# A change to a kernel

A Trainium2 kernel in raw Bass. Each change is traced through the code before it is run; then its result is given, and at the end why.

## The inputs

From the reference program:

~~~python
D_MODEL = 1024
BATCH = 1
SEQ = 1024
DEPTH = 1
DEC_BATCH = 1
DEC_SEQ = 512
PAST_LEN = 128
HEAD_DIM = 64
DIFF_HEADS = 4
DIFF_QK_DIM = HEAD_DIM
DIFF_V_DIM = 2 * HEAD_DIM
GQA_HEADS = 8
GQA_KV_HEADS = 2
GQA_GROUP = GQA_HEADS // GQA_KV_HEADS
DIFF_WIDTH = DIFF_HEADS * DIFF_V_DIM
GQA_WIDTH = GQA_HEADS * HEAD_DIM
MIX_WIDTH = DIFF_WIDTH + GQA_WIDTH
COL_SIZES = (DIFF_HEADS * 2 * DIFF_QK_DIM,
             DIFF_HEADS * 2 * DIFF_QK_DIM,
             DIFF_HEADS * DIFF_V_DIM,
             GQA_HEADS * HEAD_DIM,
             GQA_KV_HEADS * HEAD_DIM,
             GQA_KV_HEADS * HEAD_DIM)
IN_COLS = sum(COL_SIZES)
SPLITS = [int(v) for v in np.cumsum(COL_SIZES)[:-1]]
ROPE_THETA = 500000.0
PARTIAL_ROPE_DIM = HEAD_DIM // 4
AXIAL_THETA = 10000.0
GRID_W = 64
Q_BLOCK = 128
N_MEM = 256
XATTN_HEADS = 4
XATTN_HEAD_DIM = D_MODEL // XATTN_HEADS
D_FF = 2816
CONV_WIDTH = 3
EPS = 1e-6
kernel_name = "hybrid_diff_gqa2d_memxattn_convffn_encoder"
def setup_inputs(seed: int = 0) -> dict:
    key = jax.random.key(seed)
    ks = jax.random.split(key, 26)
    f32 = jnp.float32
    def nrm(k, shape, scale):
        return jax.random.normal(k, shape, f32) * scale
    def gain(k, shape):
        return 1.0 + 0.02 * jax.random.normal(k, shape, f32)
    L = DEPTH
    return {
        "x_prompt": nrm(ks[0], (BATCH, SEQ, D_MODEL), 1.0),
        "x_sample": nrm(ks[1], (DEC_BATCH, DEC_SEQ, D_MODEL), 1.0),
        "mem_prompt": nrm(ks[2], (BATCH, N_MEM, D_MODEL), 1.0),
        "mem_sample": nrm(ks[3], (DEC_BATCH, N_MEM, D_MODEL), 1.0),
        "norm_mix_g": gain(ks[4], (L, D_MODEL)),
        "w_in": nrm(ks[5], (L, D_MODEL, IN_COLS), D_MODEL ** -0.5),
        "lambda_q1": nrm(ks[6], (L, DIFF_QK_DIM), 0.1),
        "lambda_k1": nrm(ks[7], (L, DIFF_QK_DIM), 0.1),
        "lambda_q2": nrm(ks[8], (L, DIFF_QK_DIM), 0.1),
        "lambda_k2": nrm(ks[9], (L, DIFF_QK_DIM), 0.1),
        "diff_subln_g": gain(ks[10], (L, DIFF_V_DIM)),
        "gqa_q_norm_g": gain(ks[11], (L, HEAD_DIM)),
        "gqa_k_norm_g": gain(ks[12], (L, HEAD_DIM)),
        "w_out": nrm(ks[13], (L, MIX_WIDTH, D_MODEL), MIX_WIDTH ** -0.5),
        "norm_xattn_g": gain(ks[14], (L, D_MODEL)),
        "norm_mem_g": gain(ks[15], (L, D_MODEL)),
        "w_xq": nrm(ks[16], (L, D_MODEL, D_MODEL), D_MODEL ** -0.5),
        "w_xkv": nrm(ks[17], (L, D_MODEL, 2 * D_MODEL), D_MODEL ** -0.5),
        "w_xo": nrm(ks[18], (L, D_MODEL, D_MODEL), D_MODEL ** -0.5),
        "norm_ffn_g": gain(ks[19], (L, D_MODEL)),
        "w_up": nrm(ks[20], (L, D_MODEL, 2 * D_FF), D_MODEL ** -0.5),
        "conv_w": nrm(ks[21], (L, CONV_WIDTH, 2 * D_FF), 0.5),
        "conv_b": nrm(ks[22], (L, 2 * D_FF), 0.02),
        "w_down": nrm(ks[23], (L, D_FF, D_MODEL), D_FF ** -0.5),
        "final_norm_g": gain(ks[24], (D_MODEL,)),
    }
def setup_inputs(seed=0):
    import zlib
    import numpy as np
    out = dict(_drawn_inputs(seed))
    spreads = {}
    factors = {'norm_mix_g': 2.926,
     'lambda_q1': 3.896,
     'lambda_k2': 8.0,
     'diff_subln_g': 4.718,
     'gqa_q_norm_g': 8.0,
     'gqa_k_norm_g': 8.0,
     'norm_xattn_g': 8.0,
     'norm_mem_g': 8.0,
     'norm_ffn_g': 5.308,
     'conv_b': 4.883,
     'final_norm_g': 2.858}
    for name, (base, spread) in spreads.items():
        noise = np.random.default_rng([zlib.crc32(name.encode()), seed]).standard_normal(out[name].shape)
        drawn = base * np.exp(spread * noise) if base else spread * noise
        out[name] = __import__('jax').numpy.asarray(drawn.astype(out[name].dtype))
    for name, factor in factors.items():
        out[name] = (out[name] * factor).astype(out[name].dtype)
    return out
~~~

## The kernel

This version passes the check below. Parts that the changes do not touch are left out, as marked.

~~~python
import itertools
import math
from collections import deque, namedtuple
from contextlib import ExitStack
import numpy as np
import concourse.bass as bass
from concourse import mybir
F32 = mybir.dt.float32
F32R = mybir.dt.float32r
ALU = mybir.AluOpType
ACT = mybir.ActivationFunctionType
AX = mybir.AxisListType
P = 128
D = 1024
KT = D // P
SEQS = (1024, 512)
TOK = sum(SEQS)
NT = TOK // P
SEGS = [(0, 1024), (1024, 512)]
N_MEM = 256
MEM_TOK = 2 * N_MEM
MT = MEM_TOK // P
HD = 64
DIFF_HEADS = 4
GQA_HEADS = 8
GQA_GROUPS = 2
X_HEADS = 4
# ... lines 28 to 30 left out
BANK = 512
# ... lines 32 to 55 left out
UNITS = [("diff", n) for n in range(DIFF_HEADS)] + [("gqa", n) for n in range(GQA_GROUPS)]
NU = len(UNITS)
PT = SEQS[0] // P
HSLOTS, PSLOTS, COLS = 3, 6, 16
NAT = 5 * P
RAWS = 3
PARTS = 4 * X_HEADS
EARLY, FIRST_ACC = 4, 6
Done = namedtuple("Done", "roped turned scored exped split_p mixed merged stored values weights tiles first last kept")
Pair = namedtuple("Pair", "no unit diff seg head row t0 keys chunks score turn tile start length")
def unit_pairs():
    length = {"diff": (17.0, 8.6), "gqa": (7.4, 4.3)}
    pairs, now, score, turn, tile = [], 150.0, 0, 0, 0
    bounds = []
    for u, (kind, _) in enumerate(UNITS):
        diff = kind == "diff"
        begin = now
        for seg, (t0, S) in enumerate(SEGS):
            for head in range(1 if diff else 4):
                for q in range(0, S // P, 2):
                    step = length[kind][seg] * (0.87 if u == NU - 1 else 1.0)
# ... lines 77 to 83 left out
HOP = {"PE": 0.4, "DVE": 0.08, "ACT": 0.08, "POOL": 0.1}
OVERLAP = {"PE": 0.0, "DVE": 0.08, "ACT": 0.1, "POOL": 0.03}
RING = {"turn": "lo", "qk_turn": "qk_lo", "sumsq": "sub_mean", "spread": "finish"}
PATIENCE = {"PE": 0.03, "DVE": 0.23, "ACT": 0.36, "POOL": 0.23, "SP": 0.0}
SHIFT = {
    "dl": {"coef": -20.2, "combine": 6, "eps_r": 29.7, "exp": 3.9, "finish": 8.6, "hi": 7.7, "inverse": -50.1, "lo": 9, "max":
          19.8, "mix": 5.2, "out": 11.2, "score": 1.3, "spread": -12.7, "store": 5.4, "sub_mean": 2, "sub_rstd": 11, "sumsq":
          -72.3, "turn": -0.5},
    "ds": {"coef": -18.7, "combine": -16.4, "eps_r": -16.7, "exp": -3.3, "finish": -31.2, "hi": -6.7, "inverse": 43.7, "lo": 8.4,
# ... lines 93 to 105 left out
    if kind in ("proj", "nat", "qk_turn", "qk_hi", "qk_lo", "v_split", "rope", "head_mean", "head_rstd", "head_norm", "turn_round", "rope_add"):
# ... lines 107 to 112 left out
        self.after = {}
    def put(self, engine, due, takes, kind, what, *after):
        rank = due + self.shift.get(stage_of(kind, what), {}).get(kind, 0.0) if self.shift else due
        self.steps[engine].setdefault(kind, []).append((due, rank, takes, what))
        self.after[kind, what] = (engine, [o for o in after if o])
# ... lines 118 to 169 left out
def plan(pairs, bounds):
    steps = Plan(RING, PATIENCE, OVERLAP, HOP, SHIFT)
    put = steps.put
# ... lines 173 to 178 left out
        h, part = i // 4, i % 4
# ... lines 180 to 214 left out
    for i in range(NU * NT):
# ... lines 216 to 224 left out
        for s in range(4):
            slices = [("w_split", (u, 2 * s)), ("w_split", (u, 2 * s + 1))] if t == 0 else []
            if s:
                bank = ("proj", (i, s - 1))
            elif 0 < i <= NT:
                bank = ("nat", (i - 2,)) if i >= 2 else ("mem_row_out", ())
            else:
                bank = ("nat", (i - 1,)) if i else None
# ... lines 233 to 236 left out
        done = begin + 3 * gap + 1.1
# ... lines 238 to 249 left out
        else:
            first = i == DIFF_HEADS * NT
# ... lines 252 to 277 left out
    for p in pairs:
# ... lines 279 to 282 left out
        tiles = p.unit * NT + (PT if long else NT) - 1
# ... lines 284 to 289 left out
                put("PE", b, by_seg(0.46, 0.23), "score", (p, n, qt, 0), ("qk_lo", (tiles,)), olds[0], *early)
# ... lines 291 to 298 left out
                    put("PE", b, by_seg(0.91, 0.46), "score", (p, n, qt, 0), slot, ("qk_lo", (tiles,)))
# ... lines 300 to 316 left out
        first = max(ready + 0.2, free)
        free = first + space * p.chunks + 1.05
        whole = ("combine", (p, p.score + 3)) if p.diff else ("scale", (p, p.score + 1))
        merged = ("out", (prev,)) if prev else None
# ... lines 321 to 329 left out
        if p.diff:
# ... lines 331 to 333 left out
            put("PE", b + 1.0, 0.3, "sumsq", (p,), ("out", (p,)))
            put("DVE", b + 1.6, 0.15, "sub_mean", (p,), ("sumsq", (p,)), ("eps_r", (p,)))
            put("POOL", b + 2.0, 0.7, "sub_rstd", (p,), ("sub_mean", (p,)), ("spread", (pairs[p.no - 2],)) if p.no >= 2 else None)
            put("PE", b + 2.9, 0.22, "spread", (p,), ("sub_rstd", (p,)))
# ... lines 338 to 342 left out
    begin = bounds[NU - 1][0]
    before = [p for p in pairs if p.unit == NU - 2][-1]
    for k in range(KT):
        put("SP", begin + 2 + 3 * k, 0.5, "out_load", (k,), ("proj", (NU * NT - 1, 3)),
            ("mix", (before, before.chunks - 1)))
        for part in range(2):
            put("POOL", begin + 12 + 11 * k + 5 * part, 1.8, "out_split", (k, part), ("out_load", (k,)))
    whole = [p for p in pairs if p.unit == NU - 1 and p.seg == 0][-1]
    for t in range(EARLY):
        put("SP", whole.start + 14 + 3.5 * t, 0.5, "mix_load", (t,), ("store", (whole,)))
        put("POOL", pairs[-3].start + 4 * t - 1.5, 1.1, "mix_add", (t,), ("mix_load", (t,)))
        put("ACT", pairs[-3].start + 4 * t, 1.06, "mix_hi", (t,), ("mix_add", (t,)))
        put("DVE", pairs[-3].start + 4 * t + 1.2, 1.23, "mix_lo", (t,), ("mix_hi", (t,)))
    last = pairs[-1]
    for k in range(FIRST_ACC):
# ... lines 358 to 363 stand in the diff
    order = plan(pairs, bounds)
    ring, entries = {}, []
    for _, kind, what in order["PE"]:
        if kind in RING:
            key = (kind, what[0] if kind == "qk_turn" else what[0].no, what[1] if kind == "turn" else 0)
# ... lines 369 to 372 left out
    last_unit = [p for p in pairs if p.unit == NU - 1]
    with ExitStack() as ctx:
# ... lines 375 to 394 left out
        nat = sb("nat", [P, 2, NAT])
        mixed, sq = sb("mixed", [P, 2, 2 * P]), sb("sq", [P, 2 * P])
# ... lines 397 to 421 left out
        ps_s = ctx.enter_context(nc.psum_tensor("t_scores", [P, 2, 1024], F32))
        ps_t = ctx.enter_context(nc.psum_tensor("t_turn", [P, 2, BANK], F32))
        ps_p = ctx.enter_context(nc.psum_tensor("t_proj", [P, BANK], F32))
        ps_o = ctx.enter_context(nc.psum_tensor("t_acc", [P, BANK], F32))
# ... lines 426 to 436 left out
        value_stored, key_stored = [sem(f"value_stored{s}") for s in range(2)], [sem(f"key_stored{s}") for s in range(2)]
# ... lines 438 to 441 left out
        proj_done, nat_filled = sem("proj_done"), sem("nat_filled")
        head_step, head_mean_done, head_rstd_done, head_normed = sem("head_step"), sem("head_mean_done"), sem("head_rstd_done"), sem("head_normed")
        pool_step, roped, v_split = sem("pool_step"), sem("roped"), sem("v_split")
# ... lines 445 to 447 left out
        turned, pthi_done, ptlo_done, mix_done = sem("turned"), sem("pthi_done"), sem("ptlo_done"), sem("mix_done")
# ... lines 449 to 453 left out
        out_loaded, out_split, tile_hi, tile_split, tile_loaded = [sem(f"out_loaded{k}") for k in range(2)], sem("out_split"), sem("tile_hi"), sem("tile_split"), [sem(f"tile_loaded{t}") for t in range(2)]
# ... lines 455 to 482 left out
        def _(sp):
            sp.dma_start(gain_cols[:, :, :], a["gain_cols"]).then_inc(gains_loaded, 16)
            for _, kind, what in order["SP"]:
# ... lines 486 to 502 left out
                elif kind == "value_store":
                    h, o = what
                    sp.wait_ge(value_out, 4 * h + o + 1)
                    sp.dma_start(value_scratch[o * P:(o + 1) * P, h * X_HD:(h + 1) * X_HD],
                                 value_res[:, o % 2, :]).then_inc(value_stored[o % 2], 16)
# ... lines 508 to 512 left out
                elif kind == "row_load":
# ... lines 514 to 516 left out
                    sp.dma_start(x_nat[:, j % 2, :], a["mem_rows"][j] if j < MT else x_rows(j - MT)).then_inc(rows_loaded[j % 2], 16)
# ... lines 518 to 533 left out
                elif kind == "axial_load":
                    sp.wait_ge(roped, DIFF_HEADS * NT)
                    for e in range(2):
                        sp.wait_ge(key_stored[e], 16 * X_HEADS)
# ... lines 538 to 544 left out
                elif kind == "store":
                    p, = what
                    unit = UNITS[p.unit][1]
                    if p.diff:
                        sp.wait_ge(finished, p.no + 1)
                        sp.dma_start(mix_scratch[unit * P:(unit + 1) * P, p.row:p.row + 2 * P],
                                     mixed[:, p.no % 2, :]).then_inc(mixed_stored[p.no % 2], 16)
                    elif p.no < n_pairs - 1:
                        sp.wait_ge(copied, p.no + 1)
                        sp.dma_start(head_rows(p), mixed[:, p.no % 2, :]).then_inc(mixed_stored[p.no % 2], 16)
                elif kind == "out_load":
                    k, = what
                    if k == 0:
                        sp.wait_ge(proj_done, 4 * NU * NT)
# ... lines 559 to 562 left out
                elif kind == "mix_load":
# ... lines 564 to 572 left out
                    sp.dma_start(f32(h_hi[0][:, HK:KT, cols]), turned_mix[:, KT:KT + HK, cols]).then_inc(tile_loaded[t % 2], 16)
        @block.gpsimd
        def _(pool):
            nc.gpsimd.memset(ones[:, :], 1.0).then_inc(consts_made, 1)
            steps = 0
            for _, kind, what in order["POOL"]:
# ... lines 579 to 618 left out
                elif kind == "v_split":
# ... lines 620 to 634 left out
                    lo = v_lo[:, u % 2, t, :] if diff else v_hi[:, u % 2, t, HD:P]
# ... lines 636 to 642 left out
                elif kind == "rope":
# ... lines 644 to 647 left out
                    if UNITS[u][0] == "diff":
                        pool.wait_ge(nat_filled, i + 1)
                        if i:
                            pool.wait_ge(roped, i)
# ... lines 652 to 660 left out
                        nc.gpsimd.tensor_tensor(x, rot_a[:, 0:4, 0:16], rot_b[:, 0:4, 0:16], ALU.add).then_inc(roped, 1)
# ... lines 662 to 668 left out
                elif kind == "turn_round":
# ... lines 670 to 672 left out
                    pool.wait_ge(roped, i)
# ... lines 674 to 682 left out
                elif kind == "rope_add":
# ... lines 684 to 688 left out
                    nc.gpsimd.tensor_tensor(both, *(r[:, 4:5, :].to_broadcast([P, 2, HD]) for r in (rot_a, rot_b)),
                                            ALU.add).then_inc(roped, 1)
# ... lines 691 to 713 left out
        def _(pe):
# ... lines 715 to 720 left out
            for _, kind, what in order["PE"]:
# ... lines 722 to 749 left out
                elif kind == "mem_row":
                    pe.wait_ge(rstd_done, MT)
# ... lines 752 to 754 left out
                elif kind == "proj":
                    i, s = what
                    u = i // NT
                    if s == 0:
# ... lines 759 to 764 left out
                        elif 2 <= i < NT:
                            pe.wait_ge(nat_filled, i - 1)
                        elif i >= NT:
                            pe.wait_ge(nat_filled, i)
# ... lines 769 to 776 left out
                elif kind == "qk_turn":
                    i, = what
                    pe.wait_ge(roped, i + 1)
# ... lines 780 to 788 left out
                elif kind == "score":
# ... lines 790 to 792 left out
                    if n == 0 and m == 0:
                        pe.wait_ge(key_out, 2 * X_HEADS)
                        pe.wait_ge(value_out, MT * X_HEADS)
# ... lines 796 to 800 left out
                    bank = lambda z, c: ps_s[:, z % 2, c * BANK:(c + 1) * BANK]
# ... lines 802 to 815 left out
                elif kind == "turn":
# ... lines 817 to 828 left out
                    ins.then_inc(turned, 1)
                elif kind == "mix":
# ... lines 831 to 833 left out
                    if c == 0:
# ... lines 835 to 837 left out
                        else:
                            pe.wait_ge(nat_filled, NT)
                    for kk in range(2):
# ... lines 841 to 844 left out
                        for j, (l, r) in enumerate(trio):
                            ins = nc.tensor.matmul(ps_o[:, 0:2 * P], l, r, start=(c == 0 and kk == 0 and j == 0),
                                                   stop=(c == p.chunks - 1 and kk == 1 and j == len(trio) - 1))
                    ins.then_inc(mix_done, 1)
                elif kind == "first_acc":
                    k, c = what
                    if k == 0 and c == 0:
                        pe.wait_ge(tile_split, 1)
                        pe.wait_ge(out_split, 2 * KT)
                        pe.wait_ge(exp_done, pairs[-1].score + 1)
                    cols = slice(c * BANK, (c + 1) * BANK)
# ... lines 856 to 861 stand in the diff
                        pe.wait_ge(consts_made, 1)
                    pe.wait_ge(sq_done, p.no + 1)
                    slot = ring_slot("sumsq", p.no)
                    for qt in range(2):
                        ins = nc.tensor.matmul(ps_t[:, slot, qt:qt + 1], sq[:, qt * P:(qt + 1) * P], ones[:, 0:1],
# ... lines 867 to 877 left out
        def _(act):
            act.wait_ge(made, 3)
            nc.scalar.activation(rstd[:, 0:8], half[:, :], ACT.Exp)
            for _, kind, what in order["ACT"]:
# ... lines 882 to 903 left out
                elif kind == "mem_row_out":
                    act.wait_ge(row_spread, 1)
                    nc.scalar.copy(mem_row[:, :], ps_o[:, :]).then_inc(row_ready, 1)
                elif kind == "value_out":
# ... lines 908 to 912 left out
                    if v >= 2:
                        act.wait_ge(value_stored[v % 2], 16 * (v // 2))
                    nc.scalar.activation(value_res[:, v % 2, :], value_bank(o), ACT.Copy, scale=rstd[:, o:o + 1]).then_inc(value_out, 1)
                elif kind == "nat":
                    i, = what
                    act.wait_ge(proj_done, 4 * i + 4)
                    if i < NT:
                        act.wait_ge(rstd_done, MT + i + 1)
# ... lines 921 to 925 left out
                    if UNITS[i // NT][0] == "diff":
                        nc.scalar.activation(x[:, 0:3 * P], proj_bank(i), ACT.Copy, scale=r).then_inc(nat_filled, 1)
                    else:
                        nc.scalar.activation(x[:, 0:5 * HD], ps_p[:, 0:5 * HD], ACT.Copy, scale=r)
                        nc.scalar.activation(x[:, 6 * HD:7 * HD], ps_p[:, 5 * HD:6 * HD], ACT.Copy, scale=r).then_inc(nat_filled, 1)
# ... lines 931 to 955 left out
                elif kind == "hi":
                    p, c = what
                    n, slot = p.turn + c, ring["turn", p.no, c] % 2
                    act.wait_ge(turned, n + 1)
# ... lines 960 to 962 left out
                elif kind == "out":
# ... lines 964 to 967 left out
                    nc.scalar.copy(mixed[:, p.no % 2, :], ps_o[:, 0:2 * P]).then_inc(copied, 1)
                    if p.diff:
# ... lines 970 to 972 left out
                        nc.scalar.activation(sq[:, :], mixed[:, p.no % 2, :], ACT.Square).then_inc(sq_done, 1)
                elif kind == "mix_hi":
# ... lines 975 to 977 left out
                    nc.scalar.copy(h_hi[0][:, :, cols], h_raw[0][:, :, cols]).then_inc(tile_hi, 1)
# ... lines 979 to 982 left out
        def _(dve):
            steps = 0
            for _, kind, what in order["DVE"]:
# ... lines 986 to 1001 left out
                elif kind == "mean":
                    j, = what
                    dve.wait_ge(squared, j + 1)
                    nc.vector.tensor_scalar(mean_sq[:, j:j + 1], mean_sq[:, j:j + 1], EPS, None, ALU.add).then_inc(mean_done, 1)
# ... lines 1006 to 1019 left out
                elif kind == "head_mean":
                    i, = what
                    dve.wait_ge(nat_filled, i + 1)
                    if i > DIFF_HEADS * NT:
                        dve.wait_ge(roped, i)
                    else:
                        dve.wait_ge(roped, DIFF_HEADS * NT)
# ... lines 1027 to 1031 left out
                    nc.vector.tensor_reduce(vstat[:, i % 2, 0:5], s, AX.X, ALU.add).then_inc(head_step, 1)
                    steps += 1
                    dve.wait_ge(head_step, steps)
                    nc.vector.tensor_scalar(vstat[:, i % 2, 0:5], vstat[:, i % 2, 0:5], 1.0 / HD, EPS, ALU.mult,
                                            ALU.add).then_inc(head_mean_done, 1)
# ... lines 1037 to 1076 left out
                elif kind == "combine":
# ... lines 1078 to 1080 left out
                    nc.vector.scalar_tensor_tensor(p1, p2, coef[:, n % COLS:n % COLS + 1], p1, ALU.mult, ALU.add).then_inc(combined, 1)
# ... lines 1082 to 1087 left out
                elif kind == "sub_mean":
# ... lines 1089 to 1092 left out
                    nc.vector.scalar_tensor_tensor(ms[:, p.no % 2, :], ps_t[:, slot, 0:2], 1.0 / P, eps_r[:, p.no % 2, :],
                                                   ALU.mult, ALU.add).then_inc(sub_mean_done, 1)
                elif kind == "finish":
# ... lines 1096 to 1098 left out
                    nc.vector.scalar_tensor_tensor(mixed[:, p.no % 2, :], mixed[:, p.no % 2, :], sub_gain[:, 1:2],
                                                   ps_t[:, slot, 0:2 * P], ALU.mult, ALU.mult).then_inc(finished, 1)
                elif kind == "mix_lo":
# ... lines 1102 to 1104 left out
                    nc.vector.tensor_tensor(h_lo[0][:, :, cols], h_raw[0][:, :, cols], f32(h_hi[0][:, :, cols]),
                                            ALU.subtract).then_inc(tile_split, 1)
                if kind == "mean" and what[0] == MT + 2:
# ... lines 1108 to 1112 left out
                    nc.vector.tensor_reduce(lam[:, 0:2], pairs_in[:, :, 0, :], AX.X, ALU.add).then_inc(lam_step, 1)
# ... lines 1114 to 1117 left out
                elif kind == "mean" and what[0] == MT + 5:
                    dve.wait_ge(lam_exp, 1)
                    nc.vector.tensor_tensor(lam[:, 1:2], lam[:, 3:4], lam[:, 2:3], ALU.subtract).then_inc(lam_step, 1)
                    dve.wait_ge(lam_step, 5)
                    nc.vector.tensor_scalar(lam[:, 0:1], lam[:, 1:2], -LAMBDA_INIT, None, ALU.add).then_inc(lam_step, 1)
                    dve.wait_ge(lam_step, 6)
        n_scores = pairs[-1].score + 2
        done = Done((roped, NU * NT), (turned, pairs[-1].turn + pairs[-1].chunks), (score_done, n_scores), (exp_done, n_scores),
                    (ptlo_done, pairs[-1].turn + pairs[-1].chunks), (mix_done, pairs[-1].turn + pairs[-1].chunks),
                    (copied, n_pairs), [(m, 16 * (n_pairs // 2)) for m in mixed_stored],
                    [(v, 16 * MT * X_HEADS // 2) for v in value_stored], (out_split, 2 * KT), tile_split, ps_s[:, 0, :],
                    (head_rows(pairs[-1]), mixed[:, (n_pairs - 1) % 2, :], mixed_stored[(n_pairs - 1) % 2]), [])
        done.kept.extend([z[0] for z in (*done[:7], *done.stored, *done.values, done.weights)] + [tile_split])
        return done
CH = TOK // BANK
TPC = BANK // P
EB = X_HD // P
XU = X_HEADS * CH
KB = 1024
FLOOR = 17056
H_AT = [64 * KB, 96 * KB, 128 * KB]
SAMPLE = range(SEQS[0] // P, NT)
XO_TILES = [0, 1, 2, 3, 8, 9, 10, 11, 4, 5, 6, 7]
LAST = FT - 1
# ... lines 1142 to 1189 left out
def rest_plan():
    still = {e: 0.0 for e in ("PE", "DVE", "ACT", "POOL", "SP")}
    steps = Plan({}, still, still, {"PE": 0.4, "DVE": 0.1, "ACT": 0.1, "POOL": 0.12}, {})
    put = steps.put
# ... lines 1194 to 1200 left out
    for t in range(both):
# ... lines 1202 to 1212 left out
        if t >= EARLY:
            old = []
            if xo:
                old = [("o_store", (3 * (X_HEADS - 1) + XO_TILES[j] // TPC, 1)), ("acc", (t - 2, 3)) if j >= 2 else ("q", (XU - 1, 1, 1))]
# ... lines 1217 to 1221 left out
        for part in range(4):
            after = []
            if part == 0:
                after = [("m_lo", (t,))] if t >= EARLY else []
                if t == NT:
                    after += [("q_lo", (XU - 1, 1)), ("y", (t - 2,))]
                elif t == NT + 1:
                    after += [("o_out", (XU - 1, 1))]
                elif t >= 2:
# ... lines 1231 to 1237 stand in the diff
        put("ACT", done + 1.3, 1.25, "square", (t,), ("y", (t,)), ("norm_turn", (t - 2,)) if t >= 2 else None)
        put("DVE", done + 2.7, 0.15, "mean", (t,), ("square", (t,)))
        put("POOL", done + 3.0, 0.55, "rstd", (t,), ("mean", (t,)), ("scale", (t - 2,)) if t >= 2 else None)
        put("DVE", done + 3.7, 1.29, "scale", (t,), ("rstd", (t,)))
        raw = lambda z: z >= NT and XO_TILES[z - NT] < PTILES
        bank = ("h_hi" if raw(t - 2) else "h_lo", (t - 2,)) if t >= 2 else None
        if t == NT:
            bank = ("exp", (XU - 1, 1, 1))
        elif t == NT + 1:
            bank = ("pt_lo", (XU - 1,))
        put("PE", done + 5.4, 0.87, "norm_turn", (t,), ("scale", (t,)), bank if t else ("acc", (1, 3)))
        late = [("pv", (XU - 1, 1))] if t == NT + TPC else []
        put("ACT", done + 6.7, 1.0, "h_hi", (t,), ("norm_turn", (t,)), *late)
        if not raw(t):
            put("DVE", done + 7.8, 1.22, "h_lo", (t,), ("h_hi", (t,)))
    for h in range(X_HEADS):
        u = 3 * h
        b = unit_at(u)
        slot = None
        if h >= 2:
            slot = ("q", (u - 4, 1, 1))
        elif h == 1:
            slot = ("acc", (NT - 1, 3))
        put("SP", 30 if h == 0 else b - 48, 1.0, "wxq_load", (h,), slot)
        for part in range(4):
# ... lines 1263 to 1266 left out
        for part in range(2):
            put("POOL", b - (28 if h else 6) + 2 * part, 1.8, "k_split", (h, part), ("k_load", (h,)))
            put("POOL", b - (24 if h else 2) + 2 * part, 1.8, "v_split", (h, part), ("v_load", (h,)))
    for u in range(XU):
        h, c = u // CH, u % CH
        b = unit_at(u)
        for e in range(EB):
            for part in range(2):
                after = []
                if part == 0:
                    if u == 0:
                        after = [("y", (NT - 2,)), ("wxq_split", (h, 3)), ("h_lo", (TPC - 1,))]
                    else:
                        after = [("q_lo", (u - 1, e)), ("wxq_split", (h, 3)), ("h_lo", (c * TPC + TPC - 1,)) if h == 0 else None]
# ... lines 1281 to 1285 left out
        for g in range(2):
            after = [("q_lo", (u, 1)), ("k_split", (h, 1))] if g == 0 else []
# ... lines 1288 to 1299 left out
        for e in range(EB):
            bank = ("o_out", (u - 1, e)) if u else ("y", (NT - 1,))
# ... lines 1302 to 1308 left out
        for part in range(2):
# ... lines 1310 to 1324 left out
def weight_slots(nc, tag, at, count, shape, step):
    hi = [nc.alloc_sbuf_tensor_at(f"{tag}_hi{k}", shape, F32R, offset=FLOOR + at + step * k) for k in range(count)]
    lo, raw = [[nc.alloc_sbuf_tensor_at(f"{tag}_{z}{k}", shape, d, offset=FLOOR + at + step * k + step // 2) for k in range(count)]
               for z, d in (("lo", F32R), ("raw", F32))]
    return hi, lo, raw
def rest_phase(nc, block, a, key_scratch, value_scratch, mix_scratch, o_scratch, x1, x2, sums, x_rows, y_rows, ident, half,
               wo_hi, wo_lo, h_hi, h_lo, h_raw, sems, done):
    order = rest_plan()
    both = 2 * NT
    with ExitStack() as ctx:
# ... lines 1335 to 1337 left out
        wxq_lo, wxq_raw = [[sb(f"wxq_{z}{s}", [P, KT, X_HD], at * KB, d) for s, at in enumerate((160, 8))] for z, d in (("lo", F32R), ("raw", F32))]
# ... lines 1339 to 1341 left out
        q_hi, q_lo = [[sb(f"q_{z}{s}", [P, EB, BANK], (48 + 8 * s + 4 * n) * KB, F32R) for s in range(2)] for n, z in enumerate(("hi", "lo"))]
        pt_hi, pt_lo = [[sb(f"pt_{z}{s}", [P, 2, BANK], (168 + 8 * s + 4 * n) * KB, F32R) for s in range(2)] for n, z in enumerate(("hi", "lo"))]
# ... lines 1344 to 1363 left out
        sd_lo, sd_raw = [[sb(f"sd_{z}{c}", [P, BANK], (at + 2) * KB, d) for c, at in enumerate(S_SLOTS)] for z, d in (("lo", F32R), ("raw", F32))]
# ... lines 1365 to 1367 left out
        b_hi, b_lo = [{n: sb(f"b_{n}_{z}", [P, HB], int(at + d), F32R) for n, at in s_at.items()} for z, d in (("hi", 0), ("lo", KB))]
# ... lines 1369 to 1377 left out
        wop_lo, wop_raw = [{n: sb(f"{n}_{z}", [P, BANK], (at + 2) * KB, d) for n, at in W_OPERANDS.items()}
                           for z, d in (("lo", F32R), ("raw", F32))]
        wd_hi = [sb(f"wd_hi{c}", [P, BANK], at * KB, F32R) for c, at in enumerate(DOWN_SLOTS)]
        wd_lo, wd_raw = [[sb(f"wd_{z}{c}", [P, BANK], (at + 2) * KB, d) for c, at in enumerate(DOWN_SLOTS)] for z, d in (("lo", F32R), ("raw", F32))]
        we_hi = [sb(f"we_hi{c}", [P, BANK], at * KB, F32R) for c, at in enumerate((0, 4))]
        we_lo, we_raw = [[sb(f"we_{z}{c}", [P, BANK], (at + 2) * KB, d) for c, at in enumerate((0, 4))] for z, d in (("lo", F32R), ("raw", F32))]
# ... lines 1384 to 1386 left out
        g_raw = [sb(f"g_raw{c}", [P, 2 * BANK], at * KB) for c, at in enumerate((196, 200))]
# ... lines 1388 to 1396 left out
        x_p = sb("x_p", [P, PTILES, D], 32 * KB)
        gain_p, junk_p = sb("gain_p", [P, D], 96 * KB), sb("junk_p", [P, D], 100 * KB)
        small = 204 * KB
        def tiny(n, s):
            nonlocal small
            small += (4 * math.prod(s[1:]) + 31) // 32 * 32
            assert FLOOR + small <= 229376
            return sb(n, s, small - (4 * math.prod(s[1:]) + 31) // 32 * 32)
# ... lines 1405 to 1411 stand in the diff
        score_bank = lambda g: bank[:, (4 + g) * BANK:(5 + g) * BANK]
        p_bank = bank[:, 6 * BANK:8 * BANK].rearrange("p (m c) -> p m c", m=2)
        one_bank = lambda b: bank[:, b * BANK:(b + 1) * BANK]
        down_bank = lambda n: one_bank(4 + n % 4)
        tap_of = lambda j, s, i: taps[:, j, s, i:i + 1]
        gain_loaded, taps_loaded = sem("gain_loaded"), sem("taps_loaded")
# ... lines 1418 to 1420 left out
        m_hi_done, m_split, acc_done, y_done = sem("m_hi_done"), sem("m_split"), sem("acc_done"), sem("y_done")
# ... lines 1422 to 1433 left out
        def _(pool):
            pool.wait_ge(*done.mixed)
            pool.wait_ge(*done.merged)
            pool.wait_ge(done.tiles, EARLY)
            for stored in done.stored:
                pool.wait_ge(*stored)
            nc.clear_and_free_semaphores([z for z in sems if z not in done.kept])
# ... lines 1441 to 1505 left out
        def _(sp):
            sp.wait_ge(*done.roped)
            sp.dma_start(gain[:, :], a["norm_xattn_g"][0].partition_broadcast(P)).then_inc(gain_loaded, 16)
            sp.dma_start(taps[:, :, :, :], a["taps"]).then_inc(taps_loaded, 16)
            for _, kind, what in order["SP"]:
                if kind == "x_load":
                    t, = what
                    slot, loaded, stored, turn = x_slot(t)
                    if t < NT:
                        if t >= 4:
                            sp.wait_ge(stored, 16 * (turn - 1))
                            sp.wait_ge(normed_done, t - 3)
                        elif t == 0:
                            sp.wait_ge(*done.turned)
                        elif t == 2:
                            sp.wait_ge(*done.mixed)
                        src = x_rows(t)
                    else:
                        j, tile = t - NT, XO_TILES[t - NT]
                        sp.wait_ge(y_stored_mo[tile % 4], 16 * (tile // 4 + 1))
                        if j >= 3:
                            sp.wait_ge(stored, 16 * (turn - 1))
# ... lines 1528 to 1532 left out
                    if t == 1:
                        rows, last_mixed, last_stored = done.last
                        sp.wait_ge(*done.merged)
                        sp.dma_start(rows, last_mixed).then_inc(last_stored, 16)
                elif kind == "m_load":
                    t, = what
                    if t >= NT:
                        j = t - NT
                        for e in range(EB):
                            sp.wait_ge(o_stored[XO_TILES[j] // TPC][e], 16 * X_HEADS)
# ... lines 1543 to 1547 left out
                    if t == TPC:
                        sp.wait_ge(*done.scored)
                    elif t == 2 * TPC:
                        sp.wait_ge(*done.mixed)
                        sp.wait_ge(*done.turned)
                        for stored in done.stored:
                            sp.wait_ge(*stored)
# ... lines 1555 to 1562 left out
                elif kind == "y_store":
                    t, = what
                    slot, loaded, stored, turn = x_slot(t)
                    sp.wait_ge(y_done, t + 1)
                    tile = t if t < NT else XO_TILES[t - NT]
                    sp.dma_start((x1 if t < NT else x2)[tile * P:(tile + 1) * P, :], slot[:, :]).then_inc(stored, 16)
                elif kind == "wxq_load":
# ... lines 1570 to 1574 left out
                    else:
                        sp.wait_ge(*done.turned)
# ... lines 1577 to 1585 left out
                elif kind == "v_load":
# ... lines 1587 to 1589 left out
                    else:
                        sp.wait_ge(acc_done, 4 * NT)
                        for stored in done.values:
                            sp.wait_ge(*stored)
# ... lines 1594 to 1607 left out
                elif kind == "block_load":
# ... lines 1609 to 1611 left out
                    if z < 2:
                        sp.wait_ge(*done.turned)
# ... lines 1614 to 1796 left out
        def _(pool):
            steps = 0
            for _, kind, what in order["POOL"]:
                if kind == "m_add":
# ... lines 1801 to 1804 left out
                    nc.gpsimd.tensor_tensor(raw[:, HK:KT, :], raw[:, HK:KT, :], f32(hi[:, HK:KT, :]), ALU.add).then_inc(m_added, 1)
# ... lines 1806 to 1811 left out
                elif kind == "wxq_split":
                    h, part = what
                    if h == 0 and part == 0:
                        pool.wait_ge(*done.merged)
                        for stored in done.stored:
                            pool.wait_ge(*stored)
# ... lines 1818 to 1824 left out
                elif kind in ("k_split", "v_split"):
                    h, part = what
                    if kind == "k_split":
                        pool.wait_ge(k_loaded[h % 2], 16 * (h // 2 + 1))
                        hi, lo, raw = (z[h % 2][:, part, :] for z in (k_hi, k_lo, k_raw))
                    else:
                        pool.wait_ge(v_loaded[h % 2], 16 * (h // 2 + 1))
                        hi, lo, raw = (z[h % 2][:, 2 * part:2 * part + 2, :] for z in (v_hi, v_lo, v_raw))
# ... lines 1833 to 1835 left out
                    nc.gpsimd.tensor_tensor(lo, raw, f32(hi), ALU.subtract).then_inc(k_split if kind == "k_split" else v_split, 1)
# ... lines 1837 to 1983 left out
        def _(pe):
            def sample_up(i, s, k):
# ... lines 1986 to 1991 left out
                for j, (l, r) in enumerate(((wh, hh), (wh, hl), (wl, hh))):
# ... lines 1993 to 1995 left out
            for _, kind, what in order["PE"]:
                if kind == "acc":
                    t, part = what
                    if part == 0:
                        if t < EARLY:
                            pe.wait_ge(done.tiles, t + 1)
                        else:
                            pe.wait_ge(m_split, t - EARLY + 1)
# ... lines 2004 to 2009 stand in the diff
                            pe.wait_ge(o_out_done, EB * XU)
                        elif t >= 2:
                            pe.wait_ge(y_done, t - 1)
                    hi, lo, _ = m_tiles(t)
                    onto = t == 0
                    if onto and 2 * part < FIRST_ACC:
                        continue
                    for k in (2 * part, 2 * part + 1):
# ... lines 2018 to 2024 stand in the diff
                                                       stop=(k == KT - 1 and j == 2), skip_group_check=onto)
                    ins.then_inc(acc_done, 1 + FIRST_ACC // 2 if onto else 1)
                elif kind == "norm_turn":
                    t, = what
                    pe.wait_ge(normed_done, t + 1)
                    if t == NT:
                        pe.wait_ge(exp_done, TPC * XU)
                    elif t == NT + 1:
                        pe.wait_ge(pt_split, XU)
                    elif t >= 2:
                        pe.wait_ge(*turn_read(t - 2))
                    else:
                        pe.wait_ge(*(done.merged if t else done.split_p))
# ... lines 2038 to 2040 left out
                elif kind == "q":
                    u, e, part = what
                    h, c = u // CH, u % CH
                    if part == 0:
                        if u:
                            pe.wait_ge(q_split, EB * (u - 1) + e + 1)
                        elif e == 0:
                            pe.wait_ge(y_done, NT - 1)
# ... lines 2049 to 2089 left out
                elif kind == "pv":
                    u, e = what
                    h, c = u // CH, u % CH
                    if e == 0:
                        pe.wait_ge(pt_split, u + 1)
                        pe.wait_ge(v_split, 2 * (h + 1))
                        if u == 0:
                            pe.wait_ge(y_done, NT)
# ... lines 2098 to 2106 left out
                elif kind == "up":
                    s, = what
                    if s == 0:
                        pe.wait_ge(recycled, 1)
                        pe.wait_ge(y_done, both - 1)
# ... lines 2112 to 2153 left out
            def product(i, name, k):
                if k == 0:
                    pe.wait_ge(op_ready, ready_at[name, i])
                    if name == "w11":
                        pe.wait_ge(*((c11_out, i) if i else (y_done, both)))
# ... lines 2159 to 2203 left out
            def end_half(n, closing):
# ... lines 2205 to 2207 left out
                hi, lo, wh, wl = (e_hi, e_lo, we_hi, we_lo) if closing else (f_hi, f_lo, wd_hi, wd_lo)
# ... lines 2209 to 2235 left out
        def _(act):
# ... lines 2237 to 2397 left out
            first, second, whole = slice(0, BANK), slice(BANK, 2 * BANK), slice(0, 2 * BANK)
# ... lines 2399 to 2431 left out
            def w11_out(i):
                act.wait_ge(op_done, done_at(i, "w11"))
                act.wait_ge(*((value_conv, i) if i else (s_split, 2)))
                nc.scalar.copy(value[:, second], one_bank(PRODUCT_BANK["w11"])).then_inc(p1_out, 1)
# ... lines 2436 to 2506 left out
            mid(LAST, 0, second, gate[:, second], late_mid)
# ... lines 2508 to 2512 left out
            for m in range(PTILES):
                for c in range(2):
# ... lines 2515 to 2518 left out
                    nc.scalar.activation(junk_p[:, cols], x_p[:, m, cols], ACT.Square, scale=D ** -0.5,
# ... lines 2520 to 2523 left out
        def _(dve):
            for _, kind, what in order["DVE"]:
                if kind == "m_lo":
                    t, = what
                    dve.wait_ge(m_hi_done, t - EARLY + 1)
                    hi, lo, raw = m_tiles(t)
                    nc.vector.tensor_tensor(lo, raw, f32(hi), ALU.subtract).then_inc(m_split, 1)
                elif kind == "y":
                    t, = what
                    slot, loaded, stored, turn = x_slot(t)
                    dve.wait_ge(acc_done, 4 * (t + 1))
                    dve.wait_ge(loaded, 16 * turn)
                    nc.vector.tensor_tensor(slot[:, :], acc(t), slot[:, :], ALU.add).then_inc(y_done, 1)
                elif kind == "mean":
                    t, = what
                    dve.wait_ge(sumsq_done, t + 1)
                    nc.vector.tensor_scalar(stat[:, t % 2, 0:1], stat[:, t % 2, 0:1], 1.0 / D, EPS, ALU.mult, ALU.add).then_inc(mean_done, 1)
                elif kind == "scale":
                    t, = what
                    if t % NT == 0:
                        dve.wait_ge(gain_loaded, 16 * (t // NT + 1))
# ... lines 2545 to 2547 left out
                elif kind == "h_lo":
                    t, = what
                    dve.wait_ge(h_hi_done, t + 1)
                    hi, lo = h_tiles(t)
                    nc.vector.tensor_tensor(lo, turn_bank(t).rearrange("p (k c) -> p k c", k=KT), f32(hi), ALU.subtract).then_inc(h_done, 1)
# ... lines 2553 to 2594 left out
            def sample_add(i, n):
                t, cols = n % ST, slice(n // ST * BANK, (n // ST + 1) * BANK)
                dve.wait_ge(s_down, S_REST + S_DOWNS * (i - FT + 2) + n + 1)
                nc.vector.tensor_tensor(x_s[t][:, cols], down_bank(n), x_s[t][:, cols], ALU.add).then_inc(s_add, 1)
            def pair_adds(m, p):
# ... lines 2600 to 2602 left out
                for q in range(2):
                    t, cols = 2 * part + q, slice(c * BANK, (c + 1) * BANK)
                    dve.wait_ge(s_down, 2 * n + q + 1)
                    nc.vector.tensor_tensor(x_s[t][:, cols], one_bank((4 if p in ("p7", "p4", "p2") else 6) + q), x_s[t][:, cols],
                                            ALU.add).then_inc(s_add, 1)
# ... lines 2608 to 2689 left out
            def two_shifts(i, s, first, second, done_sem):
# ... lines 2691 to 2704 left out
            def gated_low(i, cols, count):
                dve.wait_ge(part_hi, count)
                hi, lo, raw = (e_hi, e_lo, conv[:, 0, :]) if i == LAST else (f_hi, f_lo, g_raw[0])
                nc.vector.tensor_tensor(lo[:, cols], raw[:, cols], f32(hi[:, cols]), ALU.subtract).then_inc(part_split, 1)
# ... lines 2709 to 2713 left out
            def prompt_add(g):
# ... lines 2715 to 2717 left out
                nc.vector.tensor_tensor(x_p[:, t, cols], down_bank(q), x_p[:, t, cols], ALU.add).then_inc(p_add, 1)
# ... lines 2719 to 2728 left out
            first, second = slice(0, BANK), slice(BANK, 2 * BANK)
            def add_s4(i):
                dve.wait_ge(op_done, done_at(i, "s4"))
                dve.wait_ge(v_done, i + 1)
                nc.vector.tensor_tensor(gate[:, second], one_bank(PRODUCT_BANK["s4"]), gate[:, second], ALU.add).then_inc(c12_done, 1)
# ... lines 2734 to 2877 left out
def build(nc, a):
# ... lines 2879 to 2888 left out
    with ExitStack() as ctx:
        block = ctx.enter_context(nc.Block())
        ident, half, made = make_constants(nc, ctx, block)
        wo_hi, wo_lo, wo_raw = weight_slots(nc, "wo", 0, KT, [P, D], 8 * KB)
        h_hi, h_lo, h_raw = [[nc.alloc_sbuf_tensor_at(f"h_{z}{c}", [P, KT, BANK], d, offset=FLOOR + H_AT[c] + 16 * KB * n)
                              for c in range(CH)] for z, d, n in (("hi", F32R, 0), ("lo", F32R, 1), ("raw", F32, 1))]
        sems = []
        done = trunk_phase(nc, block, made, sems, a, rows_of("x"), key_scratch, value_scratch, split_x, mix_scratch, ident, half, wo_hi, wo_lo, wo_raw,
                           h_hi, h_lo, h_raw)
# ... lines 2898 to 2919 left out
    cols = [[(DQ0 + u * P, P), (DK0 + u * P, P), (DV0 + u * P, P)] for u in range(DIFF_HEADS)]
# ... lines 2921 to 2952 left out
~~~

## The check

Each version is built for the chip and then run in the instruction-level simulator with its race detector on. The run must end, and the outputs must be finite and agree with the reference within bounds. A version can fail by a data race, a semaphore race, a deadlock, NaN or inf, wrong values, a read of memory that it has not written, or a refusal by the build. The simulator fills memory that was never written with NaN and refuses most reads of bytes that still belong to an earlier tile. The race detector takes semaphore waits and drains, with what follows from them, as order. Queue order serves between TensorE's matmuls and transposes, except in the row-tile case below; on another engine it does not order a compute instruction's write after an earlier compute instruction's read, whatever the distance. It also counts as data races, when nothing orders them, two engines on one PSUM bank and 32-partition quadrant, reads included; two matmuls from different row tiles of one tiling mode into one bank and quadrant; and two Pool instructions in which different Q7 cores both read or both write the same 16 partitions, the cores being counted from each operand's start partition. A wait on an engine's compute instruction covers its earlier compute instructions. Most reads of SBUF or PSUM bytes last written under another tensor's name are refused, padding included.

## Change 1, to the kernel above

~~~diff
--- before.py
+++ after.py
@@ -358,6 +358,9 @@
         for c in range(D // BANK):
             put("PE", last.start + 100 + 2 * k + c, 0.66, "first_acc", (k, c), ("mix_lo", (0,)), ("exp", (last, last.score, 0)),
                 ("out_split", (KT - 1, 1)))
+    for k in range(KT):
+        put("PE", last.start - 20 + 8 * k, 0.68, "second_acc", (k,), ("mix_lo", (1,)), ("nat", (NU * NT - 1,)), ("out_split", (k, 1)),
+            ("second_acc", (k - 1,)) if k else None)
     return steps.placed()
 def trunk_phase(nc, block, made, sems, a, x_rows, key_scratch, value_scratch, split_x, mix_scratch, ident, half, wo_hi, wo_lo, wo_raw, h_hi, h_lo, h_raw):
     pairs, bounds = unit_pairs()
@@ -856,6 +859,15 @@
                     hi, lo = h_hi[0][:, k, 0:P], h_lo[0][:, k, 0:P]
                     for j, (l, r) in enumerate(((hi, wo_hi[k]), (hi, wo_lo[k]), (lo, wo_hi[k]))):
                         nc.tensor.matmul(ps_s[:, 0, cols], l, r[:, cols], start=(k == 0 and j == 0), stop=(k == FIRST_ACC - 1 and j == 2))
+                elif kind == "second_acc":
+                    k, = what
+                    if k == 0:
+                        pe.wait_ge(tile_split, 2)
+                        pe.wait_ge(nat_filled, NU * NT)
+                    pe.wait_ge(out_split, 2 * k + 2)
+                    hi, lo = h_hi[0][:, k, P:2 * P], h_lo[0][:, k, P:2 * P]
+                    for j, (l, r) in enumerate(((hi, wo_hi[k]), (hi, wo_lo[k]), (lo, wo_hi[k]))):
+                        nc.tensor.matmul(ps_p[:, :], l, r[:, 0:BANK], start=(k == 0 and j == 0), stop=(k == KT - 1 and j == 2))
                 elif kind == "sumsq":
                     p, = what
                     if p.no == 0:
@@ -1231,7 +1243,7 @@
                     after += [("y", (t - 2,))]
             if t == NT:
                 after += [("wxo_split", (2 * part, 1)), ("wxo_split", (2 * part + 1, 1))]
-            put("PE", b + 2.74 * part, 2.74 if t or 2 * part >= FIRST_ACC else 0.0, "acc", (t, part), *after)
+            put("PE", b + 2.74 * part, 1.37 if t == 1 else 2.74 if t or 2 * part >= FIRST_ACC else 0.0, "acc", (t, part), *after)
         done = b + 11.2
         put("DVE", done, 1.23, "y", (t,), ("acc", (t, 3)), ("x_load", (t,)))
         put("SP", done + 1.5, 0.5, "y_store", (t,), ("y", (t,)))
@@ -1405,7 +1417,7 @@
         stat, max_neg, row_sum, inv = tiny("stat", [P, 2, 2]), tiny("max_neg", [P, 4]), tiny("row_sum", [P, 4]), tiny("inv", [P, 4])
         taps, last_stat = tiny("taps", [P, 4, 2, FT]), tiny("last_stat", [P, NT, 2])
         bank = ctx.enter_context(nc.psum_tensor("r_bank", [P, 8 * BANK], F32))
-        acc = lambda t: bank[:, t % 2 * D:(t % 2 + 1) * D] if t else done.first
+        acc = lambda t: bank[:, 3 * D:4 * D] if t == 1 else bank[:, t % 2 * D:(t % 2 + 1) * D] if t else done.first
         turn_bank = lambda t: bank[:, (4 + t % 2 * 2) * BANK:(6 + t % 2 * 2) * BANK]
         q_bank = lambda e: bank[:, e * BANK:(e + 1) * BANK]
         o_bank = lambda e: bank[:, (2 + e) * BANK:(3 + e) * BANK]
@@ -2004,6 +2016,8 @@
                         if t == 0:
                             pe.wait_ge(*done.weights)
                             pe.wait_ge(*done.exped)
+                        elif t == 1:
+                            pe.wait_ge(*done.merged)
                         if t == NT:
                             pe.wait_ge(q_split, EB * XU)
                         elif t == NT + 1:
@@ -2018,7 +2032,7 @@
                         if t == NT:
                             pe.wait_ge(wxo_split, 2 * k + 2)
                         wh, wl = (wo_hi[k], wo_lo[k]) if t < NT else (wxo_hi[k], wxo_lo[k])
-                        for c in range(D // BANK):
+                        for c in range(1 if t == 1 else 0, D // BANK):
                             cols = slice(c * BANK, (c + 1) * BANK)
                             for j, (l, r) in enumerate(((hi, wh), (hi, wl), (lo, wh))):
                                 ins = nc.tensor.matmul(acc(t)[:, cols], l[:, k, :], r[:, cols], start=(k == 0 and j == 0),
~~~

### Trace

1. The hunks in order.
   - Plan: `second_acc` is put on PE for k = 0..7, due `last.start - 20 + 8 * k`, after `mix_lo (1,)`, the last `nat`, `out_split (k, 1)` and its own predecessor.
   - Trunk PE: a `second_acc` branch waits on `tile_split`, `nat_filled` and `out_split`, and writes `ps_p[:, :]` from `h_hi[0]`, `h_lo[0]` columns 128..255 and from `wo_hi`, `wo_lo` columns 0..511.
   - Rest plan: the duration of `acc (1, part)` is halved.
   - Rest PSUM: `acc(1)` moves from `bank[:, D:2*D]` to `bank[:, 3*D:4*D]`.
   - Rest PE: `t == 1` waits on `done.merged`.
   - Rest PE: for `t == 1` the column loop runs only c = 1.

2. Banks. One bank holds 512 fp32 per partition, and there are 8. The trunk allocates `ps_s [P, 2, 1024]` (4 banks), `ps_t [P, 2, BANK]` (2), `ps_p` (1) and `ps_o` (1). In that order they are banks 0-3, 4-5, 6 and 7. The four fill PSUM, and `r_bank [P, 8 * BANK]` spans all eight under a new name. The new `acc(1)`, elements 3072..4095, is banks 6 and 7. By that layout its first half lies over `t_proj` and its second half over `t_acc`.

3. Does `second_acc` start before its inputs exist? For k = 0 PE waits `tile_split >= 2`. Each `mix_lo` increments it by 1, so tiles 0 and 1 are split, and columns 128..255 are tile 1. For the weights, `out_split` gets two increments per k, giving 2 at k = 0, 8 at k = 3 and 16 at k = 7. The lines of `out_split` itself are left out, but `first_acc` waits `2 * KT` on the same counter, which agrees with two parts for each of eight k. The inputs are covered.

4. Is `ps_p` free when the new group opens? Its last projection is `proj (NU*NT-1, 3)` on PE's own queue, and its last printed reader is `nat` on ACT, which copies out of `ps_p` and then increments `nat_filled`. NU*NT = 6 * 12 = 72, one increment per i. `pe.wait_ge(nat_filled, NU * NT)` therefore comes after the final evacuation. The plan also places `second_acc (0)` after `("nat", (71,))`. No write races a read there.

5. Is the accumulation well formed? `start` is set at k = 0, j = 0 and `stop` at k = 7, j = 2. All 24 matmuls go to the one bank, and none of the printed late PE steps writes `ps_p`: `score` uses `ps_s`, `turn` and `sumsq` use the turn banks, and `mix` uses `ps_o`. The Trainium skill states in its PSUM page that the first matmul's flag clears bits over only its own bank and quadrants, so interleaved groups in other banks leave these bits alone. The output is 512 fp32 columns, exactly one bank, and the operands match `first_acc` in shape and type.

6. Could PE block for ever? The waits need `mix_lo (1,)`, the last `nat` and the splits. All three are listed in the plan's `after`. `mix_lo (1,)` goes back through `mix_hi`, `mix_add` and `mix_load` to the store of the last segment-0 pair of the last unit. None of those depends on `second_acc`. The ordering code is left out, but no cycle appears in the printed edges.

7. Semaphore clearing: the rest pool waits `done.mixed`, `done.merged`, `done.tiles` and the stores, then clears what is not kept. `tile_split` and `out_split` are kept; `nat_filled` is not. Could the clear meet PE's new wait? `second_acc (0)` is due 20 before the last pair starts, and the last `mix` belongs to that last pair, so by its due time the wait precedes the final `mix_done` on PE's queue. The full placement is unprinted; by due times this closes.

8. Rest, `acc (1, *)`. At t = 1, part 0, PE waits `tile_split >= 2` and `(copied, n_pairs)`. The last `out` copy from `ps_o` is thereby finished before bank 7 is written. Then k = 0..7 with c = 1 writes `acc(1)[:, 512:1024]`, bank 7, with a start at k = 0. `ins` is set in each part, so `acc_done` gains 1 per part: 4 after t = 0 (one increment of 1 + 3), and 8 after t = 1. `y (1)` waits `4 * (t + 1)` = 8. The counts agree.

9. Neighbours of the moved banks. `turn_bank(1)` is also banks 6-7, but `norm_turn (1)` waits `normed_done >= 2`, which follows `scale (1)` and so `y (1)`. `turn_bank(0)` is banks 4-5, disjoint from `acc(1)`. `acc(2)` uses banks 0-1 after `y_done >= 1`. `acc(3)` uses banks 2-3, with the trunk's exps already waited for at t = 0 through `done.exped`. For t = 13 the lambda still gives banks 2-3. Nothing collides.

10. Who writes the bytes that `y (1)` reads, and under which name? DVE executes `nc.vector.tensor_tensor(slot[:, :], acc(t), slot[:, :], ALU.add)` with `acc(1) = bank[:, 3072:4096]`, all under `r_bank`. Bank 7 was written in step 8 under `r_bank`. Bank 6 is skipped there by `range(1 if t == 1 else 0, ...)`, so its last writer is `matmul(ps_p[:, :], ...)` under `t_proj`. Does any printed step rewrite bank 6 through `bank` between the two? `norm_turn (1)` is the first rest step shown on banks 6-7, and it comes after `y (1)`. `p_bank` is also banks 6-7 but serves the later attention.

11. Does the tile-0 case take the same path? No. `first_acc` writes `ps_s`, `done.first` is `ps_s[:, 0, :]`, and `acc(0)` returns that handle, so the rest phase writes and reads tile 0 under the trunk's own name. The changed line hands tile 1 no such handle. `Done` carries nothing for `ps_p`, and `acc(1)` is the new tensor's view. The physical values in bank 6 would be the right sums, yet the check refuses most reads of bytes last written under another tensor's name. This holds on every schedule, since `y (1)` always follows `second_acc`.

12. Weighing: the waits, counts, banks and operands of the new group close. The one thing left open is bank 6, written as `t_proj` and read as `r_bank`. It is met early in the rest phase, at the second residual addition, before any output could show wrong values. The forecast is that the simulator refuses the read in `y (1)`.

Verdict before the run: it reads memory that it has not written, or goes out of bounds (chance of passing: 5 in 100).

### Result

The version read memory that it had not written, or went out of bounds.

~~~text
RuntimeError: Attempt to read data for psum tensor r_bank (id: 5) accessed memory that's potentially conflicting with
  - t_proj (line 427, 
~~~

## Trying a fix

Step 10 found this fault. The message's `t_proj` at line 427 is `ps_p`, bank 6, last written by `second_acc`; `r_bank` is the name under which `y (1)` reads it, and bank 7 belongs to it rightly. The path behind the 427 is cut off.

~~~diff
--- before.py
+++ after.py
@@ -62,5 +62,5 @@
 PARTS = 4 * X_HEADS
 EARLY, FIRST_ACC = 4, 6
-Done = namedtuple("Done", "roped turned scored exped split_p mixed merged stored values weights tiles first last kept")
+Done = namedtuple("Done", "roped turned scored exped split_p mixed merged stored values weights tiles first second last kept")
 Pair = namedtuple("Pair", "no unit diff seg head row t0 keys chunks score turn tile start length")
 def unit_pairs():
@@ -1138,5 +1138,5 @@
                     (ptlo_done, pairs[-1].turn + pairs[-1].chunks), (mix_done, pairs[-1].turn + pairs[-1].chunks),
                     (copied, n_pairs), [(m, 16 * (n_pairs // 2)) for m in mixed_stored],
-                    [(v, 16 * MT * X_HEADS // 2) for v in value_stored], (out_split, 2 * KT), tile_split, ps_s[:, 0, :],
+                    [(v, 16 * MT * X_HEADS // 2) for v in value_stored], (out_split, 2 * KT), tile_split, ps_s[:, 0, :], ps_p[:, :],
                     (head_rows(pairs[-1]), mixed[:, (n_pairs - 1) % 2, :], mixed_stored[(n_pairs - 1) % 2]), [])
         done.kept.extend([z[0] for z in (*done[:7], *done.stored, *done.values, done.weights)] + [tile_split])
@@ -2548,5 +2548,9 @@
                     dve.wait_ge(acc_done, 4 * (t + 1))
                     dve.wait_ge(loaded, 16 * turn)
-                    nc.vector.tensor_tensor(slot[:, :], acc(t), slot[:, :], ALU.add).then_inc(y_done, 1)
+                    if t == 1:
+                        nc.vector.tensor_tensor(slot[:, 0:BANK], done.second, slot[:, 0:BANK], ALU.add)
+                        nc.vector.tensor_tensor(slot[:, BANK:D], acc(t)[:, BANK:D], slot[:, BANK:D], ALU.add).then_inc(y_done, 1)
+                    else:
+                        nc.vector.tensor_tensor(slot[:, :], acc(t), slot[:, :], ALU.add).then_inc(y_done, 1)
                 elif kind == "mean":
                     t, = what
~~~

`y (1)` now reads bank 6 as `t_proj` and bank 7 as `r_bank`, each under its writer's name, as `done.first` already does for tile 0. The halves of `slot` are disjoint, and one increment on the second add keeps `y_done` at `t + 1`; the first add is covered by it. The new field stands behind `done[:7]`. The main risk left is the clear of `nat_filled`, if the unprinted placement puts PE's wait after the last `mix`. Chance of passing: 85 in 100.

The patched version passed the check.

The passing run confirms that both halves of tile 1 may be read under these handles, and it found no semaphore race in the clearing of `nat_filled`; the patched version was not run on a chip. The patch gives `y (1)` the same banks and sums through another name, so it only quiets the check. Nothing of the change is given up, at the price of one more DVE instruction. No printed line shows another place to mend.

## Why change 1 failed

The rule that decides the case is the check's own: most reads of bytes last written under another tensor's name are refused. Before the change, both halves of `acc(1)` were written and read through `bank[:, D:2 * D]`, so one name served throughout.

Only the checker objects. The layout puts the sum in the bank being read, and `dve.wait_ge(acc_done, 4 * (t + 1))` waits for 8, reached by later PE matmuls. The Trainium skill's TensorE page says matmuls complete in program order, so the sum has landed. Not run on a chip.

The trace in hindsight. The forecast was right, for the right cause. Steps 10 and 11 decided it.

Step 10 says `norm_turn (1)` "is the first rest step shown on banks 6-7"; `acc (1, *)` writes bank 7 earlier, as step 8 itself records. The words hold for bank 6 only, and the finding stands.

Step 2 took the bank layout from allocation order; the message confirms that `r_bank` and `t_proj` overlap. Steps 6 and 7 leaned on left-out placement code. The patched version keeps the new waits and passes, so the simulator found no deadlock or clearing race there; the chip is not run.

To carry over. When bytes are written through one tensor and read later, follow each part to the tensor name under which it is read: for most reads, matching banks and sound waits do not satisfy this checker if that name differs from the last writer's. Another view of the same tensor is no such difference.
